# A change to a kernel

A Trainium2 kernel in raw Bass for eight cores. Each change is traced through the code before it is run; then its result is given, and at the end why.

## The inputs

From the reference program:

~~~python
D_MODEL = 1024
BATCH = 8
SEQ = 2048
DEPTH = 1
DEC_BATCH = 32
DEC_SEQ = 1
PAST_LEN = 16384
HEAD_DIM = 64
A_HEADS = 8
A_GROUPS = ((128, 1), (512, 4), (2048, 16))
A_WIDTH = A_HEADS * HEAD_DIM
B_HEADS = D_MODEL // HEAD_DIM
B_WIDTH = B_HEADS * HEAD_DIM
DECAY_LORA = 64
AAA_LORA = 64
GATE_LORA = 160
D_FF = -(-8 * D_MODEL // (3 * 256)) * 256
ROPE_THETA = 10000.0
NORM_EPS = 1e-6
GN_EPS = 64e-5
STREAM_BLOCK = 128
A_COLS = len(A_GROUPS) * 3 * A_WIDTH
SHIFT_COLS = 3 * B_WIDTH + DECAY_LORA + AAA_LORA + GATE_LORA
IN_COLS = A_COLS + SHIFT_COLS + 2 * D_MODEL
def setup_inputs(seed: int = 0) -> dict:
    key = jax.random.key(seed)
    ks = jax.random.split(key, 32)
    nrm = jax.random.normal
    buf_lens = [min(w, PAST_LEN) for (w, _) in A_GROUPS]
    return {
        'x_prompt': nrm(ks[0], (BATCH, SEQ, D_MODEL), jnp.float32),
        'x_sample': nrm(ks[1], (DEC_BATCH, DEC_SEQ, D_MODEL), jnp.float32),
        'cache_kv_g1': nrm(ks[2], (DEPTH, DEC_BATCH, buf_lens[0], 2, A_HEADS, HEAD_DIM), jnp.float32),
        'cache_kv_g2': nrm(ks[3], (DEPTH, DEC_BATCH, buf_lens[1], 2, A_HEADS, HEAD_DIM), jnp.float32),
        'cache_kv_g3': nrm(ks[4], (DEPTH, DEC_BATCH, buf_lens[2], 2, A_HEADS, HEAD_DIM), jnp.float32),
        'state_shift': nrm(ks[5], (DEPTH, DEC_BATCH, SHIFT_COLS), jnp.float32),
        'state_wkv': 0.3 * nrm(ks[6], (DEPTH, DEC_BATCH, B_HEADS, HEAD_DIM, HEAD_DIM), jnp.float32),
        'norm_mix': 1.0 + 0.05 * nrm(ks[7], (DEPTH, D_MODEL), jnp.float32),
        'w_in': nrm(ks[8], (DEPTH, D_MODEL, IN_COLS), jnp.float32) * D_MODEL ** -0.5,
        'mu_shift': jax.random.uniform(ks[9], (DEPTH, SHIFT_COLS), jnp.float32),
        'w0': -1.0 + 0.5 * nrm(ks[10], (DEPTH, B_WIDTH), jnp.float32),
        'w2': 0.5 * nrm(ks[11], (DEPTH, DECAY_LORA, B_WIDTH), jnp.float32) * DECAY_LORA ** -0.5,
        'a0': 0.1 * nrm(ks[12], (DEPTH, B_WIDTH), jnp.float32),
        'a2': 0.5 * nrm(ks[13], (DEPTH, AAA_LORA, B_WIDTH), jnp.float32) * AAA_LORA ** -0.5,
        'g2': nrm(ks[14], (DEPTH, GATE_LORA, B_WIDTH), jnp.float32) * GATE_LORA ** -0.5,
        'k_k': 0.85 + 0.05 * nrm(ks[15], (DEPTH, B_WIDTH), jnp.float32),
        'k_a': 1.0 + 0.05 * nrm(ks[16], (DEPTH, B_WIDTH), jnp.float32),
        'r_k': 0.1 * nrm(ks[17], (DEPTH, B_HEADS, HEAD_DIM), jnp.float32),
        'gn_w': 1.0 + 0.05 * nrm(ks[18], (DEPTH, B_WIDTH), jnp.float32),
        'gn_b': 0.02 * nrm(ks[19], (DEPTH, B_WIDTH), jnp.float32),
        'w_proj_a': nrm(ks[20], (DEPTH, A_WIDTH, D_MODEL), jnp.float32) * A_WIDTH ** -0.5,
        'w_proj_b': nrm(ks[21], (DEPTH, B_WIDTH, D_MODEL), jnp.float32) * B_WIDTH ** -0.5,
        'w_out': nrm(ks[22], (DEPTH, D_MODEL, D_MODEL), jnp.float32) * D_MODEL ** -0.5,
        'norm_ffn': 1.0 + 0.05 * nrm(ks[23], (DEPTH, D_MODEL), jnp.float32),
        'w_gate': nrm(ks[24], (DEPTH, D_MODEL, D_FF), jnp.float32) * D_MODEL ** -0.5,
        'w_up': nrm(ks[25], (DEPTH, D_MODEL, D_FF), jnp.float32) * D_MODEL ** -0.5,
        'w_down': nrm(ks[26], (DEPTH, D_FF, D_MODEL), jnp.float32) * D_FF ** -0.5,
        'norm_final': 1.0 + 0.05 * nrm(ks[27], (D_MODEL,), jnp.float32),
    }
~~~

## The kernel

This version passes the check below. Parts that the changes do not touch are left out, as marked.

~~~python
import numpy as np
from contextlib import ExitStack
import concourse.bass as bass
import concourse.mybir as mybir
from concourse.bass_utils import run_bass_kernel_spmd
F32 = mybir.dt.float32
BF16 = mybir.dt.bfloat16
ALU = mybir.AluOpType
AF = mybir.ActivationFunctionType
AX = mybir.AxisListType
D = 1024
T = 2048
NB = 16
# ... lines 14 to 20 left out
C0D = 0.6065306597126334
# ... lines 22 to 48 left out
    ss_, tt_ = np.arange(128)[:, None], np.arange(128)[None, :]
# ... lines 50 to 60 left out
    def by(self, *key):
        self.n += 1
        self.new[key] = self.n
        return self.sem, 1
    def to(self, *key):
        return self.sem, self.at[key] if self.at else 1
def build(tables):
# ... lines 68 to 121 left out
    with ExitStack() as st:
        def sem(name):
            return st.enter_context(nc.semaphore(name))
# ... lines 125 to 131 left out
        ps = st.enter_context(nc.psum_tensor("ps", [128, 4096], F32))
        pb = [ps[:, i * 512:(i + 1) * 512] for i in range(8)]
        pbh = [t_.bitcast(BF16) for t_ in pb]
        ident = sb(st, "ident", [128, 128], F32)
# ... lines 136 to 149 left out
            n.ss = sb(ph, tag + "ss", [128, 4 * (NB + 1)], F32)
# ... lines 151 to 201 left out
        Ws = Wr[:, 0:14592].rearrange("p (k c) -> p k c", k=8)
        hx = Wr[:, 15360:15424].rearrange("p (k s) -> p k s", k=8)
# ... lines 204 to 213 left out
            nA = norm_tiles(ph, "A", norm_mix_d, False, 6)
# ... lines 215 to 253 left out
            v.tensor_copy(out=hx, in_=hT[:, :, SC0:SC0 + 8]).then_inc(*V.by("hx"))
# ... lines 255 to 292 left out
        d_nr, d_nin, d_oa, d_spill = [sem(f"d_rows_out{i}") for i in range(3)], [sem(f"d_rows_in{i}") for i in range(3)], [sem(f"d_oa_out{i}") for i in range(2)], sem("d_spill")
# ... lines 294 to 795 left out
        NU, LAG_P, LAG_C, LAG_O = 32, 4, 5, 9
        DP, DV, DA, DG = count("DP"), count("DV"), count("DA"), count("DG")
        d_dc, d_dc2, d_dcp = sem("d_rwkv_const"), sem("d_rwkv_const2"), sem("d_rwkv_const_cast")
        d_hc, d_ob, d_wkvp = [sem(f"d_hchunk{i}") for i in range(2)], [sem(f"d_ob_out{i}") for i in range(2)], sem("d_wkvp_out")
        d_lwout, d_lwin, d_xgout, d_xgin = sem("d_lw_out"), sem("d_lw_in"), sem("d_xg_out"), sem("d_xg_in")
        dx = st.enter_context(ExitStack())
        praw = sb(dx, "praw", [128, 27, 8], F32)
        mu_c = sb(dx, "mu_c", [128, 27], F32)
        omm_c = sb(dx, "omm_c", [128, 27], F32)
        cols8 = sb(dx, "cols8", [128, 5, 8], F32)
        gnc = sb(dx, "gnc", [128, 2, 8], F32)
        hw0, ha0, c2ka, hrk = [sb(dx, n_, [128, 8], F32) for n_ in ("hw0", "ha0", "c2ka", "hrk")]
        w2a2 = sb(dx, "w2a2", [128, 1024], F32)
        g2a = sb(dx, "g2a", [128, 1024], F32)
        g2b = sb(dx, "g2b", [32, 1024], F32)
        bo2 = sb(dx, "bo2", [128, 2], F32)
# ... lines 812 to 816 left out
        cst = sb(dx, "cst", [128, 4], F32)
        with ExitStack() as ph2:
# ... lines 819 to 825 left out
            lw = sb(ph2, "lw", [128, 512], F32)
            rr, kq, kk, kk2, dec, al, kf = [sb(ph2, n_, [128, 512], F32) for n_ in ("rr", "kq", "kk", "kk2", "dec", "al", "kf")]
            gam = sb(ph2, "gam", [128, 4, 129], F32)
            dinv = sb(ph2, "dinv", [128, 8], F32)
# ... lines 830 to 836 left out
            Vt2 = [sb(ph2, f"Vt2{i}", [128, 8, 64], BF16) for i in range(2)]
# ... lines 838 to 843 left out
            Mtm = sb(ph2, "Mtm", [128, 4, 64], F32)
            M0 = [sb(ph2, f"M0{i}", [128, 4, 64], BF16) for i in range(4)]
            ysb = sb(ph2, "ysb", [128, 512], F32)
            yc = [sb(ph2, f"yc{i}", [128, 4, 512], F32) for i in range(2)]
            var = sb(ph2, "var", [128, 4, 8], F32)
            rstd = [sb(ph2, f"rstd{i}", [128, 4, 8], F32) for i in range(2)]
            bv = sb(ph2, "bv", [128, 512], F32)
            so = sb(ph2, "so", [128, 512], F32)
            ob = [Wr[:, 14592:15104], sb(ph2, "ob1", [128, 512], BF16)[:]]
        E0, E1, C0_, C1, C2 = 0, 1, 5, 6, 7
        S01 = ps[:, 1024:2048].rearrange("p (g s t) -> p g s t", g=8, s=2)
        S2 = pb[4]
        def wide(lt):
            return 32 if lt == 14 else 128
# ... lines 858 to 867 left out
        first_tile = {}
# ... lines 869 to 881 left out
        def D_pool(p):
            p.memset(carry[:], 0.0).then_inc(*DG.by("carry0"))
            p.wait_ge(*DG.to("carry0"))
            def normed(o):
                oa, og = o % 4, o // 4
                v4 = yc[og % 2][:, :, oa * 128:(oa + 1) * 128].rearrange("p b (h i) -> p b h i", h=2)
                p.wait_ge(*DV.to("rstd", og))
                p.tensor_tensor(out=v4, in0=v4, in1=rstd[og % 2][:, :, 2 * oa:2 * oa + 2].unsqueeze(3).broadcast_to([128, 4, 2, 64]), op=ALU.mult).then_inc(*DG.by("yn", o))
            for i, (e, lt) in enumerate(order):
                hh, n, a_, _ = unit(e)
# ... lines 892 to 904 left out
                if lt == 8 + a_:
                    cg = e // 4
# ... lines 907 to 910 left out
                    p.wait_ge(*DA.to("ginv", e))
                    p.wait_ge(*DV.to("k2", e))
                    p.tensor_tensor(out=Kf[cg % 2][:, a_, :], in0=kf[:], in1=dec[:], op=ALU.mult).then_inc(*DG.by("KT", e))
                if hh == 0 and n == 3 and lt == 8 + a_:
                    p.wait_ge(*DP.to("proj", e, lt))
                    for q in range(3):
                        src = A_COLS + q * 1024 + 512 + a_ * 128
# ... lines 918 to 924 stand in the diff
                if i < 4:
                    cols = slice(i // 2 * 512, (i // 2 + 1) * 512)
                    dst, src = ((Wpa, w_pa_d), (Wpb, w_pb_d))[i % 2]
                    p.dma_start(out=dst[:, :, cols], in_=src.rearrange("(kc p) c -> p kc c", p=128)[:, :, cols]).then_inc(d_e1, 16)
                elif i < 8:
                    cols = slice((i - 4) * 512, (i - 3) * 512)
# ... lines 931 to 934 left out
            p.wait_ge(d_dcp, 64)
        def D_sync(s):
# ... lines 937 to 943 stand in the diff
                    for i in range(2):
                        s.wait_ge(d_oa[i], 16 * NB // 2)
                    s.dma_start(out=hc1[0][:], in_=hT_d[:, :, 0:512]).then_inc(d_in[0][0], 16)
                    s.dma_start(out=qc1[0][:], in_=qT_d[:, :, 0:512]).then_inc(d_in[0][1], 16)
                if t % 4 == 0 and cg < 7:
                    if t:
                        s.wait_ge(*DP.to("proj", t - 1, 11))
# ... lines 951 to 964 left out
                if t >= LAG_O:
                    o = t - LAG_O
                    oh, on, oa, _ = unit(o)
# ... lines 968 to 978 left out
        def D_tensor(pe):
            def mm(out, lhsT, rhs, start=True, stop=True):
                return pe.matmul(out, lhsT=lhsT, rhs=rhs, start=start, stop=stop, skip_group_check=True)
            def hv(hp):
                return slice(hp * 64, (hp + 1) * 64)
            def proj(e, lt, bk):
                cg = e // 4
                for kc in range(8):
                    ins = mm(pb[bk][0:wide(lt), :], Ws[:, kc, lt * 128:lt * 128 + wide(lt)], hc[cg % 2][:, kc, :], kc == 0, kc == 7)
                ins.then_inc(*DP.by("proj", e, lt))
            def grams(p, src, key):
                cg, q = p // 4, p % 4
                for j in range(2):
                    tok = slice(q * 128 + j * 64, q * 128 + j * 64 + 64)
                    for a_ in range(4):
                        for hp in range(2):
                            ins = mm(S01[hv(hp), j * 4 + a_, :, :], src[cg % 2][hv(hp), a_, tok], AR[cg % 3][hv(hp), a_, :, tok])
                ins.then_inc(*DP.by(key, p))
            def step(p, k):
                for g in range(8):
                    for hp in range(2):
                        lo = slice(0 if k < 5 else 1, 1 if k == 1 else 2)
                        ins = mm(S01[hv(hp), g, lo, :], Lt[hv(hp), g, :], NW[hv(hp), g, lo, :] if k > 1 else G1[p % 2][hv(hp), g, lo, :])
                ins.then_inc(*DP.by("NW", p, k))
                if k < 6:
                    for g in range(8):
                        for hp in range(2):
                            ins = mm(S2[hv(hp), g * 64:(g + 1) * 64], NW[hv(hp), g, 0, :] if k > 1 else G1[p % 2][hv(hp), g, 0, :], Lt[hv(hp), g, :])
                    ins.then_inc(*DP.by("L", p, k))
            def rhs_rows(c, j):
                cg, q, b_ = c // 4, c % 4, c % 2
                if j == 0:
                    pe.wait_ge(*DV.to("W", c, 5))
                tok = slice(q * 128 + j * 64, q * 128 + j * 64 + 64)
                for a_ in range(4):
                    for hp in range(2):
                        mm(pb[C0_][hv(hp), a_ * 64:(a_ + 1) * 64], G2[b_][hv(hp), j * 4 + a_, 0, :], Vt2[b_][hv(hp), j * 4 + a_, :], a_ == 0, False)
                if j:
                    pe.wait_ge(*DV.to("M0", c, 0))
                elif c % 16:
# ... lines 1019 to 1031 left out
            def state(c, j):
                b_ = c % 2
                for a_ in range(4):
                    for hp in range(2):
                        mm(pb[C1][hv(hp), a_ * 64:(a_ + 1) * 64], BK[b_][hv(hp), 1, j * 4 + a_, :], Vt2[b_][hv(hp), j * 4 + a_, :], j == 0 and a_ == 0, False)
                pe.wait_ge(*DA.to("U", c, j))
                for a_ in range(4):
                    for hp in range(2):
                        ins = mm(pb[C1][hv(hp), a_ * 64:(a_ + 1) * 64], BK[b_][hv(hp), 0, j * 4 + a_, :], Uu[j][hv(hp), a_, :], False, a_ == 3)
                ins.then_inc(*DP.by("M", c, j))
            def outputs(c, s_):
                cg, q, b_ = c // 4, c % 4, c % 2
                for a_ in range(4):
                    for k in range(3):
                        for hp in range(2):
                            j = hp ^ s_
                            tok = slice(q * 128 + j * 64, q * 128 + j * 64 + 64)
                            lhsT, rhs = ((AR[cg % 3][hv(hp), a_, 1, tok], M0[2 * (c % 2) + j][hv(hp), a_, :]),
                                         (G1[b_][hv(hp), j * 4 + a_, 1, :], Uu[j][hv(hp), a_, :]),
                                         (G2[b_][hv(hp), j * 4 + a_, 1, :], Vt2[b_][hv(hp), j * 4 + a_, :]))[k]
                            ins = mm(pb[C2][hv(j), a_ * 128 + hp * 64:a_ * 128 + hp * 64 + 64], lhsT, rhs, k == 0, k == 2)
                ins.then_inc(*DP.by("y", c, s_))
            pe.wait_ge(d_dc, 64)
            pe.wait_ge(d_dcp, 64)
            for t in range(NU + LAG_O):
                e, p, c, o = t, t - LAG_P, t - LAG_C, t - LAG_O
                if t == LAG_C:
                    pe.wait_ge(d_dc2, 64)
# ... lines 1060 to 1065 stand in the diff
                    if n == 0:
                        if hh == 0 and a_ == 0:
# ... lines 1068 to 1094 stand in the diff
                        pe.wait_ge(*DV.to("A", p + 3))
                        pe.wait_ge(*DG.to("KT", p + 3))
                    if p:
                        pe.wait_ge(*DV.to("W", p - 1, 5))
                    grams(p, Bf, "G1")
                if isC:
                    if c:
                        pe.wait_ge(*DA.to("U", c - 1, 1))
                    rhs_rows(c, 0)
                if isO:
                    if c - 1 < NU:
                        pe.wait_ge(*DV.to("yc", c - 1))
                        if c % 16 == 0:
                            pe.wait_ge(*DV.to("wkvp", c - 1))
                    else:
# ... lines 1110 to 1137 stand in the diff
                    if isE and n == 3:
# ... lines 1139 to 1153 stand in the diff
                    else:
# ... lines 1155 to 1172 stand in the diff
                        pe.wait_ge(*(DV.to("A", NU - 1) if e == NU else DA.to("BK", p - 1)))
                    bkt = pbh[E1].rearrange("p (s g t) -> p s g t", s=2, g=8)
                    for s_, src in enumerate((Bf, Kf)):
                        for j in range(2):
                            tok = slice(q * 128 + j * 64, q * 128 + j * 64 + 64)
                            for ap in range(4):
# ... lines 1179 to 1192 stand in the diff
                    for j in range(2):
                        tok = slice(q * 128 + j * 64, q * 128 + j * 64 + 64)
                        for ap in range(4):
                            for hp in range(2):
# ... lines 1197 to 1230 stand in the diff
                    else:
                        pe.wait_ge(*DA.to("dec", e))
                    for b_ in range(4):
                        for hp in range(2):
# ... lines 1235 to 1250 stand in the diff
                    for ap in range(4):
                        ins = pe.transpose(pb[C2][0:64, ap * 128:(ap + 1) * 128], Mst[:, ap, :], ident[:])
                    ins.then_inc(*DP.by("wkvp", c))
        def D_scalar(a):
            for t in range(NU + LAG_O):
                e, p, c = t, t - LAG_P, t - LAG_C
                isE, isP, isC = e < NU, 0 <= p < NU, 0 <= c < NU
                hh, n, a_, cg = unit(e)
                def shifted(lt):
                    i = first_tile[e, lt]
                    ct, bk = gct(hh, lt), dict(tiles_of(e))[lt]
                    a.wait_ge(*DP.to("proj", e, lt))
                    if i >= 2:
                        a.wait_ge(*DV.to("mix", *order[i - 2]))
                        a.wait_ge(*DG.to("save", *order[i - 2]))
                    a.activation(out=tmix[i % 2][0:wide(lt), 1:513], in_=pb[bk][0:wide(lt), :], func=AF.Identity, scale=mu_c[0:wide(lt), ct:ct + 1]).then_inc(*DA.by("tmix", e, lt))
                if isE:
# ... lines 1268 to 1291 stand in the diff
                if isE:
                    shifted(4 + a_)
                if isC:
# ... lines 1295 to 1347 stand in the diff
                    if c == 16:
                        a.wait_ge(d_wkvp, 16)
                    a.activation(out=ysb[:], in_=yc[cc % 2][:, q, :], func=AF.Square, scale=0.125).then_inc(*DA.by("ysq", c))
                    if q == 3:
                        a.wait_ge(*DV.to("var", c))
                        a.activation(out=rstd[cc % 2][:], in_=var[:], func=AF.Sqrt, bias=cst[:, 1:2]).then_inc(*DA.by("std", cc))
        def evac_NL(a, p, k):
            if k < 5:
                a.wait_ge(*DP.to("L", p, k))
                a.copy(out=NW[:, :, 0, :], in_=S01[:, :, 0, :]).then_inc(*DA.by("N", p, k))
            else:
                a.wait_ge(*DP.to("L", p, k))
            a.copy(out=Lt[:].rearrange("p g t -> p (g t)"), in_=S2[:, :]).then_inc(*DA.by("L", p, k))
        def D_vector(v):
            def tt_(out, in0, in1, op=ALU.mult):
                return v.tensor_tensor(out=out, in0=in0, in1=in1, op=op)
            def settled(*key):
                v.wait_ge(*DV.to(*key))
# ... lines 1366 to 1377 left out
            maskG8 = maskG[:].rearrange("p (s t) -> p s t", s=2).unsqueeze(1).broadcast_to([128, 8, 2, 64])
            maskL8 = maskL[:].unsqueeze(1).broadcast_to([128, 8, 64])
            eye8 = eye2.unsqueeze(1).broadcast_to([128, 8, 64])
            for t in range(NU + LAG_O):
                e, p, c, o = t, t - LAG_P, t - LAG_C, t - LAG_O
                isE, isP, isC, isO = e < NU, 0 <= p < NU, 0 <= c < NU, o >= 0
                hh, n, a_, cg = unit(e)
                oh, on, oa, og = unit(o)
# ... lines 1386 to 1389 left out
                def mix(lt, dst):
                    i = first_tile[e, lt]
                    w_, ct, bk = wide(lt), gct(hh, lt), dict(tiles_of(e))[lt]
                    v.wait_ge(*DA.to("tmix", e, lt))
                    v.wait_ge(*DG.to("restore", e, lt))
                    v.scalar_tensor_tensor(out=dst, in0=pb[bk][0:w_, :], scalar=omm_c[0:w_, ct:ct + 1], in1=tmix[i % 2][0:w_, 0:512], op0=ALU.mult, op1=ALU.add).then_inc(*DV.by("mix", e, lt))
                if 0 <= c - 1 < NU:
                    v.wait_ge(*DA.to("ysq", c - 1))
                    v.tensor_reduce(out=var[:, (c - 1) % 4, :], in_=ysb[:].rearrange("p (h i) -> p h i", h=8), axis=AX.X, op=ALU.add).then_inc(*DV.by("var", c - 1))
                    if c % 4 == 0:
                        v.wait_ge(*DA.to("std", c // 4 - 1))
                        v.reciprocal(out=rstd[(c // 4 - 1) % 2][:], in_=rstd[(c // 4 - 1) % 2][:]).then_inc(*DV.by("rstd", c // 4 - 1))
                    if c % 16 == 0:
                        v.wait_ge(*DP.to("wkvp", c - 1))
                        settled("var", c - 1)
                        v.tensor_copy(out=ysb[0:64, :], in_=pb[C2][0:64, :]).then_inc(*DV.by("wkvp", c - 1))
                if isC and c % 16 == 0:
                    v.memset(Mst[:], 0.0).then_inc(*DV.by("Mst0", c))
# ... lines 1408 to 1425 stand in the diff
                    tt_(G1[p % 2][:], S01, maskG8).then_inc(*DV.by("G1", p))
                if isO:
                    v.wait_ge(*DP.to("bonus", o))
                    tt_(bv[:], pb[C2][:, :], Vf[og % 3][:, oa, :]).then_inc(*DV.by("bv", o))
                if isE:
                    mix(4 + a_, kq[:])
# ... lines 1432 to 1447 stand in the diff
                    v.scalar_tensor_tensor(out=so[:], in0=pb[C2][:, :], scalar=gnc[:, 0, 4 * oh + oa:4 * oh + oa + 1], in1=bv[:], op0=ALU.mult, op1=ALU.add).then_inc(*DV.by("so", o))
                if isE:
                    v.wait_ge(*DA.to("dec", e))
# ... lines 1451 to 1460 stand in the diff
                    tt_(Mtm[:].rearrange(fl), pb[C1][:, 0:256], Mst[:].rearrange(fl), ALU.add).then_inc(*DV.by("Mtm", c))
                    settled("Mtm", c)
# ... lines 1463 to 1493 stand in the diff
                        v.wait_ge(d_ob[o % 2], 16 * (o // 2))
                    settled("so", o)
                    v.scalar_tensor_tensor(out=ob[o % 2], in0=so[:], scalar=gnc[:, 1, 4 * oh + oa:4 * oh + oa + 1], in1=pb[C2][:, :], op0=ALU.add, op1=ALU.mult).then_inc(*DV.by("ob", o))
                if isP:
# ... lines 1498 to 1509 stand in the diff
                    v.wait_ge(*DP.to("y", c, 1))
                    v.tensor_reduce(out=var[:, q, :], in_=y8, axis=AX.X, op=ALU.add).then_inc(*DV.by("ym", c))
                    settled("ym", c)
# ... lines 1513 to 1520 stand in the diff
            v.tensor_tensor(out=dst, in0=S01[:, :, 1, :], in1=NW[:, :, 1, :], op=ALU.add).then_inc(*DV.by("W", p, k))
        XP, XV, XA = count("XP"), count("XV"), count("XA")
        d_xin, d_xshift, d_xs, d_xsn = sem("d_x_in"), sem("d_shift_out"), sem("d_wkvs_out"), sem("d_wkvs_in")
# ... lines 1524 to 1580 left out
        def X_tensor(pe, i):
            def mm(out, lhsT, rhs, start=True, stop=True):
                return pe.matmul(out, lhsT=lhsT, rhs=rhs, start=start, stop=stop, skip_group_check=True)
# ... lines 1584 to 1648 left out
            def tt_(out, in0, in1, op=ALU.mult):
                return v.tensor_tensor(out=out, in0=in0, in1=in1, op=op)
            def settled(*key):
                v.wait_ge(*XV.to(*key))
# ... lines 1653 to 1673 left out
                v.tensor_scalar(out=xm[0:32, 26, :], in0=xm[0:32, 26, :], scalar1=0.5, scalar2=0.5, op0=ALU.mult, op1=ALU.add).then_inc(*XV.by("xg"))
# ... lines 1675 to 1690 left out
                v.scalar_tensor_tensor(out=X5[:, :, 3, :], in0=sx[:], scalar=1.0, in1=k_, op0=ALU.add, op1=ALU.mult).then_inc(*XV.by("k2"))
# ... lines 1692 to 1697 left out
                v.tensor_scalar(out=kax[:], in0=ps4(96), scalar1=1e-24, scalar2=None, op0=ALU.max).then_inc(*XV.by("ssmax"))
# ... lines 1699 to 2081 left out
~~~

## The check

Each version is built for the chip and then run in the instruction-level simulator with its race detector on. The run must end, and the outputs must be finite and agree with the reference within bounds. A version can fail by a data race, a semaphore race, a deadlock, NaN or inf, wrong values, a read of memory that it has not written, or a refusal by the build. The simulator fills memory that was never written with NaN and refuses most reads of bytes that still belong to an earlier tile.

## Change 1, to the kernel above

~~~diff
--- before.py
+++ after.py
@@ -918,7 +918,7 @@
                         p.dma_start(out=Ws[:, :, q * 512 + a_ * 128:q * 512 + (a_ + 1) * 128], in_=w_in_v[:, :, src:src + 128]).then_inc(d_ws[a_], 16)
             p.wait_ge(*DP.to("proj", NU - 1, 11))
             p.wait_ge(*DP.to("D2", NU - 1))
-            p.wait_ge(*DV.to("A", NU - 1))
+            p.wait_ge(*DV.to("rk", NU - 1))
             p.wait_ge(*DG.to("KT", NU - 1))
             for i, o in enumerate(range(NU - LAG_O, NU)):
                 normed(o)
@@ -937,7 +937,7 @@
             for t in range(NU + LAG_O):
                 hh, n, a_, cg = unit(t)
                 if t == NU + LAG_C:
-                    s.wait_ge(*DV.to("A", NU - 1))
+                    s.wait_ge(*DV.to("rk", NU - 1))
                     s.wait_ge(*DG.to("KT", NU - 1))
                     s.wait_ge(*DP.to("gate", 27))
                     s.wait_ge(*DV.to("Mst", NU - 1))
@@ -1060,6 +1060,7 @@
                 isE, isP, isC, isO = e < NU, 0 <= p < NU, 0 <= c < NU, o >= 0
                 hh, n, a_, cg = unit(e)
                 oh, on, oa, og = unit(o)
+                cp, q = p // 4, p % 4
                 if isE:
                     if a_ == 0:
                         pe.wait_ge(d_hc[cg % 2], 16 * (cg // 2 + 1))
@@ -1068,27 +1069,18 @@
                             pe.wait_ge(d_ws[4], 64)
                         elif hh:
                             pe.wait_ge(d_ws[a_], 48)
-                    if n == 3:
-                        lts = [a_, 4 + a_, 8 + a_] + ([12, 13, 14] if hh == 0 and a_ == 0 else [])
-                        if a_:
-                            pe.wait_ge(*DA.to("praw", e - 1, 4 if e == 13 else 2))
-                        pe.wait_ge(*DV.to("ssmax", e - 1))
-                        for i, lt in enumerate(lts):
-                            for kc in range(8):
-                                ins = mm(pb[C1][0:wide(lt), 272 + 8 * i:280 + 8 * i], Ws[:, kc, lt * 128:lt * 128 + wide(lt)], hx[:, kc, :], kc == 0, kc == 7)
-                        ins.then_inc(*DP.by("praw", e))
-                    if a_ == 0 and hh == 0:
+                    if (e, 12) in first_tile:
                         if e:
                             pe.wait_ge(*DV.to("A", e - 1))
                         proj(e, 12, E1)
-                    if a_ == 2 and hh == 0:
+                    if (e, 13) in first_tile:
                         pe.wait_ge(*DV.to("A", e - 1))
                         proj(e, 13, E1)
-                        pe.wait_ge(*(DA.to("Vt2", p - 1) if p >= 1 else DA.to("al", e - 1)))
+                        pe.wait_ge(*(DA.to("Vt2", p - 1) if p >= 1 else DV.to("mix", e - 1, 8 + a_ - 1)))
                         proj(e, 14, E0)
                         pe.wait_ge(*DV.to("mix", e, 14))
                     elif e:
-                        pe.wait_ge(*(DA.to("Vt2", p - 1) if p >= 1 else DA.to("al", e - 1)))
+                        pe.wait_ge(*(DA.to("Vt2", p - 1) if p >= 1 else DV.to("mix", e - 1, 8 + (a_ - 1) % 4)))
                     proj(e, a_, E0)
                 if isP:
                     if p % 4 == 0:
@@ -1110,28 +1102,42 @@
                         pe.wait_ge(*DV.to("ob", o - 1))
                     mm(pb[C2][:, :], bonesb[:], rk[og % 3][:, oa, :]).then_inc(*DP.by("bonus", o))
                 if isE:
-                    if a_ == 0 and hh == 0:
+                    if (e, 12) in first_tile:
                         pe.wait_ge(*DV.to("mix", e, 12))
-                    elif a_ == 2 and hh == 0:
+                    elif (e, 13) in first_tile:
                         pe.wait_ge(*DV.to("mix", e, 13))
                     else:
                         pe.wait_ge(*DV.to("A", e - 1))
                     proj(e, 4 + a_, E1)
+                if isP:
+                    pe.wait_ge(*DV.to("G1", p))
+                    grams(p, Kf, "G2")
                 if isC:
                     solve_rows(c, 0)
                 if isP:
                     if p:
                         pe.wait_ge(*DA.to("L", p - 1, 5))
-                    cp, q = p // 4, p % 4
                     for j in range(2):
                         tok = slice(q * 128 + j * 64, q * 128 + j * 64 + 64)
                         for ap in range(4):
                             for hp in range(2):
                                 ins = mm(S2[hv(hp), (j * 4 + ap) * 64:(j * 4 + ap + 1) * 64], AR[cp % 3][hv(hp), ap, 0, tok], Bf[cp % 2][hv(hp), ap, tok])
                     ins.then_inc(*DP.by("L0", p))
-                if isE:
-                    pe.wait_ge(*DV.to("mix", e, a_))
-                    proj(e, 8 + a_, E0)
+                if isO:
+                    pe.wait_ge(*DV.to("bv", o))
+                    pe.wait_ge(*DG.to("yn", o))
+                    for b_ in range(4):
+                        ins = pe.transpose(pb[C2][:, b_ * 128:(b_ + 1) * 128], yc[og % 2][:, b_, oa * 128:(oa + 1) * 128], ident[:])
+                    ins.then_inc(*DP.by("yT", o))
+                if isE and n == 3:
+                    lts = [a_, 4 + a_, 8 + a_] + ([12, 13, 14] if hh == 0 and a_ == 0 else [])
+                    if a_:
+                        pe.wait_ge(*DA.to("praw", e - 1, 4 if e == 13 else 2))
+                    pe.wait_ge(*DV.to("ssmax", e - 1))
+                    for i, lt in enumerate(lts):
+                        for kc in range(8):
+                            ins = mm(pb[C1][0:wide(lt), 272 + 8 * i:280 + 8 * i], Ws[:, kc, lt * 128:lt * 128 + wide(lt)], hx[:, kc, :], kc == 0, kc == 7)
+                    ins.then_inc(*DP.by("praw", e))
                 if isC:
                     if c:
                         pe.wait_ge(*(DV.to("ssmax", t - 1) if t <= NU else DV.to("Mtm", c - 1)))
@@ -1139,15 +1145,11 @@
                         pe.wait_ge(*DA.to("praw", e, 4 if e == 12 else 2))
                     state(c, 0)
                 if isP:
-                    pe.wait_ge(*DV.to("G1", p))
-                    grams(p, Kf, "G2")
-                if isO:
-                    pe.wait_ge(*DV.to("bv", o))
-                    pe.wait_ge(*DG.to("yn", o))
-                    for b_ in range(4):
-                        ins = pe.transpose(pb[C2][:, b_ * 128:(b_ + 1) * 128], yc[og % 2][:, b_, oa * 128:(oa + 1) * 128], ident[:])
-                    ins.then_inc(*DP.by("yT", o))
+                    pe.wait_ge(*DV.to("G2", p))
+                    pe.wait_ge(*DV.to("L0", p))
+                    step(p, 1)
                 if isE:
+                    pe.wait_ge(*DV.to("mix", e, a_))
                     pe.wait_ge(*DV.to("mix", e, 4 + a_))
                     if hh:
                         pe.wait_ge(d_lwin, 16 * (n + 1))
@@ -1155,18 +1157,35 @@
                         pe.wait_ge(*DA.to("lw", e - a_))
                     ac = slice((4 * hh + a_) * 128, (4 * hh + a_ + 1) * 128)
                     mm(pb[E1][:, :], w2a2[0:64, ac], lw[0:64, :]).then_inc(*DP.by("dec", e))
+                    mm(pb[E0][:, :], w2a2[64:128, ac], lw[64:128, :]).then_inc(*DP.by("al", e))
                 if isC:
                     rhs_rows(c, 1)
                 if isP:
-                    pe.wait_ge(*DV.to("G2", p))
-                    pe.wait_ge(*DV.to("L0", p))
-                    step(p, 1)
+                    pe.wait_ge(*DV.to("W", p, 0))
+                    pe.wait_ge(*DA.to("L", p, 1))
+                    step(p, 2)
                 if isE:
-                    pe.wait_ge(*DV.to("mix", e, 8 + a_))
-                    mm(pb[E0][:, :], w2a2[64:128, ac], lw[64:128, :]).then_inc(*DP.by("al", e))
+                    pe.wait_ge(*DA.to("al", e))
+                    proj(e, 8 + a_, E0)
                 if isC:
                     solve_rows(c, 1)
                 if isP:
+                    pe.wait_ge(*DV.to("W", p, 1))
+                    pe.wait_ge(*DA.to("L", p, 2))
+                    step(p, 3)
+                if isC:
+                    state(c, 1)
+                if isO:
+                    pe.wait_ge(*DV.to("so", o))
+                    if oh:
+                        pe.wait_ge(d_xgin, 32 * (on + 1))
+                    oc = slice((4 * oh + oa) * 128, (4 * oh + oa + 1) * 128)
+                    mm(pb[C2][:, :], g2a[:, oc], xg[og % 3][:], True, False)
+                    mm(pb[C2][:, :], g2b[:, oc], xh[og % 3][:], False, True).then_inc(*DP.by("gate", o))
+                if isP:
+                    pe.wait_ge(*DV.to("W", p, 2))
+                    pe.wait_ge(*DA.to("L", p, 3))
+                    step(p, 4)
                     if isE:
                         pe.wait_ge(*DA.to("dec", e))
                     else:
@@ -1179,14 +1198,26 @@
                                 for hp in range(2):
                                     ins = pe.transpose(bkt[hv(hp), s_, j * 4 + ap, :], src[cp % 2][hv(hp), ap, tok], identb[hv(hp), hv(hp)])
                     ins.then_inc(*DP.by("BK", p))
-                    pe.wait_ge(*DV.to("W", p, 0))
-                    pe.wait_ge(*DA.to("L", p, 1))
-                    step(p, 2)
+                if isE:
+                    pe.wait_ge(*DA.to("kk2", e))
+                    if isC:
+                        pe.wait_ge(*DV.to("Mtm", c))
+                    for b_ in range(4):
+                        ins = mm(pb[C1][:, 256 + 2 * b_:258 + 2 * b_], kk2[:, b_ * 128:(b_ + 1) * 128], bo2[:])
+                    ins.then_inc(*DP.by("ss", e))
+                if isP:
+                    pe.wait_ge(*DV.to("W", p, 3))
+                    pe.wait_ge(*DA.to("L", p, 4))
+                    step(p, 5)
                 if isC:
-                    state(c, 1)
+                    if isO:
+                        pe.wait_ge(*DV.to("ob", o))
+                    elif c:
+                        pe.wait_ge(*DV.to("yc", c - 1))
+                    outputs(c, 0)
                 if isP:
                     if isE:
-                        pe.wait_ge(*DA.to("al", e))
+                        pe.wait_ge(*DV.to("mix", e, 8 + a_))
                     else:
                         pe.wait_ge(*DA.to("Vt2", p - 1))
                     vtt = pbh[E0].rearrange("p (g t) -> p g t", g=16)
@@ -1197,34 +1228,6 @@
                                 ins = pe.transpose(vtt[hv(hp), j * 4 + ap, :], Vf[cp % 3][hv(hp), ap, tok], identb[hv(hp), hv(hp)])
                     ins.then_inc(*DP.by("Vt2", p))
                 if isE:
-                    pe.wait_ge(*DA.to("kk2", e))
-                    if isC:
-                        pe.wait_ge(*DV.to("Mtm", c))
-                    for b_ in range(4):
-                        ins = mm(pb[C1][:, 256 + 2 * b_:258 + 2 * b_], kk2[:, b_ * 128:(b_ + 1) * 128], bo2[:])
-                    ins.then_inc(*DP.by("ss", e))
-                if isP:
-                    pe.wait_ge(*DV.to("W", p, 1))
-                    pe.wait_ge(*DA.to("L", p, 2))
-                    step(p, 3)
-                if isO:
-                    pe.wait_ge(*DV.to("so", o))
-                    if oh:
-                        pe.wait_ge(d_xgin, 32 * (on + 1))
-                    oc = slice((4 * oh + oa) * 128, (4 * oh + oa + 1) * 128)
-                    mm(pb[C2][:, :], g2a[:, oc], xg[og % 3][:], True, False)
-                    mm(pb[C2][:, :], g2b[:, oc], xh[og % 3][:], False, True).then_inc(*DP.by("gate", o))
-                if isP:
-                    pe.wait_ge(*DV.to("W", p, 2))
-                    pe.wait_ge(*DA.to("L", p, 3))
-                    step(p, 4)
-                if isC:
-                    if isO:
-                        pe.wait_ge(*DV.to("ob", o))
-                    elif c:
-                        pe.wait_ge(*DV.to("yc", c - 1))
-                    outputs(c, 0)
-                if isE:
                     pe.wait_ge(*DV.to("D2", e))
                     if isP:
                         pe.wait_ge(*DA.to("BK", p))
@@ -1235,16 +1238,12 @@
                             ins = mm(pb[E1][hv(hp), b_ * 128:(b_ + 1) * 128], dinv[:, 2 * b_ + hp:2 * b_ + hp + 1].broadcast_to([128, 64]), ident[:])
                     ins.then_inc(*DP.by("D2", e))
                 if isP:
-                    pe.wait_ge(*DV.to("W", p, 3))
-                    pe.wait_ge(*DA.to("L", p, 4))
-                    step(p, 5)
+                    pe.wait_ge(*DV.to("W", p, 4))
+                    pe.wait_ge(*DA.to("L", p, 5))
+                    step(p, 6)
                 if isC:
                     pe.wait_ge(*DP.to("y", c, 0))
                     outputs(c, 1)
-                if isP:
-                    pe.wait_ge(*DV.to("W", p, 4))
-                    pe.wait_ge(*DA.to("L", p, 5))
-                    step(p, 6)
                 if isC and c % 16 == 15:
                     pe.wait_ge(*DV.to("Mst", c))
                     pe.wait_ge(*DV.to("yc", c))
@@ -1268,24 +1267,18 @@
                     if e == 0:
                         a.wait_ge(d_dc, 64)
                         a.wait_ge(*DV.to("cst"))
-                    if a_ == 0 and hh == 0:
+                    if (e, 12) in first_tile:
                         shifted(12)
-                        a.wait_ge(*DV.to("mix", e, 12))
-                        a.activation(out=lw[0:64, :], in_=lw[0:64, :], func=AF.Tanh).then_inc(*DA.by("lw", e))
-                    if a_ == 2 and hh == 0:
+                    if (e, 13) in first_tile:
                         shifted(13)
                         shifted(14)
                         a.wait_ge(*DV.to("mix", e, 14))
                         a.activation(out=xg[cg % 3][:], in_=xg[cg % 3][:], func=AF.Tanh, scale=0.5).then_inc(*DA.by("xg", e))
                         a.activation(out=xh[cg % 3][:], in_=xh[cg % 3][:], func=AF.Tanh, scale=0.5).then_inc(*DA.by("xh", e))
-                    if n == 3:
-                        a.wait_ge(*DP.to("praw", e))
-                        for i in range(3):
-                            a.copy(out=praw[:, i * 8 + 4 * hh + a_, :], in_=pb[C1][:, 272 + 8 * i:280 + 8 * i]).then_inc(*DA.by("praw", e, i))
-                        if hh == 0 and a_ == 0:
-                            a.copy(out=praw[:, 24:26, :], in_=pb[C1][:, 296:312].rearrange("p (i s) -> p i s", i=2)).then_inc(*DA.by("praw", e, 3))
-                            a.copy(out=praw[0:32, 26, :], in_=pb[C1][0:32, 312:320]).then_inc(*DA.by("praw", e, 4))
                     shifted(a_)
+                    if (e, 12) in first_tile:
+                        a.wait_ge(*DV.to("mix", e, 12))
+                        a.activation(out=lw[0:64, :], in_=lw[0:64, :], func=AF.Tanh).then_inc(*DA.by("lw", e))
                 if isC:
                     a.wait_ge(*DP.to("R", c, 0))
                     a.copy(out=Rh[:].rearrange("p a i -> p (a i)"), in_=pb[C0_][:, 0:256]).then_inc(*DA.by("R", c, 0))
@@ -1295,53 +1288,61 @@
                     a.wait_ge(*DP.to("U", c, 0))
                     a.copy(out=Uu[0][:].rearrange("p a i -> p (a i)"), in_=pb[C0_][:, 256:512]).then_inc(*DA.by("U", c, 0))
                 if isE:
-                    shifted(8 + a_)
+                    if n == 3:
+                        a.wait_ge(*DP.to("praw", e))
+                        for i in range(3):
+                            a.copy(out=praw[:, i * 8 + 4 * hh + a_, :], in_=pb[C1][:, 272 + 8 * i:280 + 8 * i]).then_inc(*DA.by("praw", e, i))
+                        if hh == 0 and a_ == 0:
+                            a.copy(out=praw[:, 24:26, :], in_=pb[C1][:, 296:312].rearrange("p (i s) -> p i s", i=2)).then_inc(*DA.by("praw", e, 3))
+                            a.copy(out=praw[0:32, 26, :], in_=pb[C1][0:32, 312:320]).then_inc(*DA.by("praw", e, 4))
                     a.wait_ge(*DV.to("mix", e, 4 + a_))
                     if e:
                         a.wait_ge(*DP.to("ss", e - 1))
                         a.wait_ge(*DV.to("A", e - 1))
                     a.activation(out=kk2[:], in_=kq[:], func=AF.Square, scale=cols8[:, 2, 4 * hh + a_:4 * hh + a_ + 1]).then_inc(*DA.by("kk2", e))
-                    a.activation(out=kk[:], in_=kq[:], func=AF.Copy, scale=cols8[:, 2, 4 * hh + a_:4 * hh + a_ + 1]).then_inc(*DA.by("kk", e))
+                if isP:
+                    evac_NL(a, p, 1)
+                if isE:
                     a.wait_ge(*DP.to("dec", e))
                     if e:
                         a.wait_ge(*DV.to("BT", e - 1))
                         a.wait_ge(*DG.to("KT", e - 1))
                     a.activation(out=dec[:], in_=pb[E1][:, :], func=AF.Tanh, scale=0.5, bias=hw0[:, 4 * hh + a_:4 * hh + a_ + 1]).then_inc(*DA.by("dec", e))
+                    a.wait_ge(*DP.to("al", e))
+                    a.activation(out=al[:], in_=pb[E0][:, :], func=AF.Tanh, scale=0.5, bias=ha0[:, 4 * hh + a_:4 * hh + a_ + 1]).then_inc(*DA.by("al", e))
+                if isP:
+                    evac_NL(a, p, 2)
                 if isC:
                     a.wait_ge(*DP.to("R", c, 1))
                     a.copy(out=Rh[:].rearrange("p a i -> p (a i)"), in_=pb[C0_][:, 0:256]).then_inc(*DA.by("R", c, 1))
-                if isP:
-                    evac_NL(a, p, 1)
                 if isE:
-                    a.wait_ge(*DP.to("al", e))
+                    a.wait_ge(*DA.to("al", e))
                     if e:
-                        a.wait_ge(*DV.to("BT", e - 1))
-                    a.activation(out=al[:], in_=pb[E0][:, :], func=AF.Tanh, scale=0.5, bias=ha0[:, 4 * hh + a_:4 * hh + a_ + 1]).then_inc(*DA.by("al", e))
-                    a.wait_ge(*DA.to("al", e))
+                        a.wait_ge(*DV.to("rk", e - 1))
                     a.activation(out=kf[:], in_=al[:], func=AF.Identity, scale=cols8[:, 3, 4 * hh + a_:4 * hh + a_ + 1], bias=c2ka[:, 4 * hh + a_:4 * hh + a_ + 1]).then_inc(*DA.by("kf", e))
+                    shifted(8 + a_)
                 if isC:
                     a.wait_ge(*DP.to("U", c, 1))
                     a.copy(out=Uu[1][:].rearrange("p a i -> p (a i)"), in_=pb[C0_][:, 256:512]).then_inc(*DA.by("U", c, 1))
                 if isP:
-                    a.wait_ge(*DP.to("BK", p))
-                    a.copy(out=BK[p % 2][:].rearrange("p s g t -> p (s g t)"), in_=pbh[E1]).then_inc(*DA.by("BK", p))
+                    evac_NL(a, p, 3)
                 if isE:
                     a.wait_ge(*DV.to("cs", e, 3))
                     d4 = dec[:].rearrange("p (b t) -> p b t", b=4)
                     a.activation(out=gam[:, :, 1:129], in_=d4, func=AF.Exp, scale=-C0D / 2).then_inc(*DA.by("gam", e))
                     a.activation(out=gC[cg % 3][:, a_, :], in_=d4[:, :, 127], func=AF.Exp, scale=-C0D / 2).then_inc(*DA.by("gC", e))
-                if isP:
-                    evac_NL(a, p, 2)
+                    a.wait_ge(*DA.to("gC", e))
+                    a.activation(out=dec[:], in_=dec[:], func=AF.Exp, scale=C0D / 2, bias=cst[:, 0:1]).then_inc(*DA.by("ginv", e))
+                if isP:
+                    evac_NL(a, p, 4)
+                if isE:
+                    a.activation(out=kk[:], in_=kq[:], func=AF.Copy, scale=cols8[:, 2, 4 * hh + a_:4 * hh + a_ + 1]).then_inc(*DA.by("kk", e))
+                if isP:
+                    a.wait_ge(*DP.to("BK", p))
+                    a.copy(out=BK[p % 2][:].rearrange("p s g t -> p (s g t)"), in_=pbh[E1]).then_inc(*DA.by("BK", p))
+                    evac_NL(a, p, 5)
                     a.wait_ge(*DP.to("Vt2", p))
                     a.copy(out=Vt2[p % 2][:].rearrange("p g t -> p (g t)"), in_=pbh[E0][:, 0:512]).then_inc(*DA.by("Vt2", p))
-                if isE:
-                    a.wait_ge(*DA.to("gC", e))
-                    a.activation(out=dec[:], in_=dec[:], func=AF.Exp, scale=C0D / 2, bias=cst[:, 0:1]).then_inc(*DA.by("ginv", e))
-                if isP:
-                    evac_NL(a, p, 3)
-                    evac_NL(a, p, 4)
-                if isP:
-                    evac_NL(a, p, 5)
                 if isC:
                     q, cc = c % 4, c // 4
                     a.wait_ge(*DV.to("yc", c))
@@ -1408,18 +1409,19 @@
                     v.memset(M0[2 * (c % 2)][:], 0.0).then_inc(*DV.by("Mzero", c))
                     settled("Mzero", c)
                 if isE:
-                    if a_ == 0 and hh == 0:
+                    if (e, 12) in first_tile:
                         if e:
                             v.wait_ge(*DP.to("al", e - 1))
                             v.wait_ge(d_lwout, 16 * n)
                         mix(12, lw[:])
-                    if a_ == 2 and hh == 0:
+                    if (e, 13) in first_tile:
                         if n == 3:
                             v.wait_ge(d_xgout, 96)
                         mix(13, xg[cg % 3][:])
                         mix(14, xh[cg % 3][:])
                     if e:
                         v.wait_ge(*DG.to("KT", e - 1))
+                        settled("rk", e - 1)
                     mix(a_, rr[:])
                 if isP:
                     v.wait_ge(*DP.to("G1", p))
@@ -1432,16 +1434,13 @@
                 if isP:
                     v.wait_ge(*DP.to("L0", p))
                     tt_(Lt[:], S2[:, :].rearrange("p (g t) -> p g t", g=8), maskL8).then_inc(*DV.by("L0", p))
+                    v.wait_ge(*DP.to("G2", p))
+                    tt_(G2[p % 2][:], S01, maskG8).then_inc(*DV.by("G2", p))
                     settled("G1", p)
                     tt_(NW[:, :, 1, :], G1[p % 2][:, :, 0, :], eye8, ALU.add).then_inc(*DV.by("W", p, 0))
-                if isE:
-                    mix(8 + a_, Vf[cg % 3][:, a_, :])
                 if isC:
                     v.wait_ge(*DP.to("M", c, 0))
                     tt_(M0[2 * (c % 2) + 1][:].rearrange("p a i -> p (a i)"), pb[C1][:, 0:256], Mst[:].rearrange("p a i -> p (a i)"), ALU.add).then_inc(*DV.by("M0", c, 0))
-                if isP:
-                    v.wait_ge(*DP.to("G2", p))
-                    tt_(G2[p % 2][:], S01, maskG8).then_inc(*DV.by("G2", p))
                 if isO:
                     v.wait_ge(*DP.to("yT", o))
                     settled("bv", o)
@@ -1451,10 +1450,12 @@
                     for b_ in range(4):
                         blk = slice(b_ * 128, (b_ + 1) * 128)
                         v.tensor_tensor_scan(out=dec[:, blk], data0=cst[:, 3:4].broadcast_to([128, 128]), data1=dec[:, blk], initial=0.0, op0=ALU.add, op1=ALU.add).then_inc(*DV.by("cs", e, b_))
-                    v.wait_ge(*DA.to("kf", e))
-                    settled("mix", e, 4 + a_)
-                    tt_(kf[:], kq[:], kf[:]).then_inc(*DV.by("k2", e))
-                    settled("k2", e)
+                if isP:
+                    evac_W(v, p, 1)
+                if isE:
+                    mix(8 + a_, Vf[cg % 3][:, a_, :])
+                if isP:
+                    evac_W(v, p, 2)
                 if isC:
                     v.wait_ge(*DP.to("M", c, 1))
                     fl = "p a i -> p (a i)"
@@ -1463,31 +1464,6 @@
                     gcb = gC[c // 4 % 3][:, :, c % 4:c % 4 + 1].broadcast_to([128, 4, 64])
                     tt_(M0[2 * ((c + 1) % 2)][:], Mtm[:], gcb).then_inc(*DV.by("M0", c, 1))
                     tt_(Mst[:], Mtm[:], gcb).then_inc(*DV.by("Mst", c))
-                if isP:
-                    evac_W(v, p, 1)
-                if isE:
-                    v.wait_ge(*DP.to("ss", e))
-                    v.tensor_scalar(out=dinv[:], in0=pb[C1][:, 256:264], scalar1=1e-24, scalar2=None, op0=ALU.max).then_inc(*DV.by("ssmax", e))
-                    settled("ssmax", e)
-                    v.reciprocal(out=dinv[:], in_=dinv[:]).then_inc(*DV.by("D2", e))
-                    if e == 0:
-                        for i in range(2):
-                            v.wait_ge(d_oa[i], 16 * NB // 2)
-                    v.scalar_tensor_tensor(out=rk[cg % 3][:, a_, :], in0=rr[:], scalar=hrk[:, 4 * hh + a_:4 * hh + a_ + 1], in1=kf[:], op0=ALU.mult, op1=ALU.mult).then_inc(*DV.by("rk", e))
-                if isP:
-                    evac_W(v, p, 2)
-                if isE:
-                    if a_ == 2 and hh == 0:
-                        v.wait_ge(*DA.to("xh", e))
-                        v.tensor_scalar(out=xg[cg % 3][:], in0=xg[cg % 3][:], scalar1=0.5, scalar2=0.5, op0=ALU.mult, op1=ALU.add).then_inc(*DV.by("xg", e))
-                        v.tensor_scalar(out=xh[cg % 3][:], in0=xh[cg % 3][:], scalar1=0.5, scalar2=0.5, op0=ALU.mult, op1=ALU.add).then_inc(*DV.by("xh", e))
-                    v.wait_ge(*DA.to("kk", e))
-                    v.scalar_tensor_tensor(out=al[:], in0=al[:], scalar=1.0, in1=kk[:], op0=ALU.add, op1=ALU.mult).then_inc(*DV.by("B0", e))
-                    v.wait_ge(*DA.to("gam", e))
-                    v4_ = "p (b t) -> p b t"
-                    v.wait_ge(*DA.to("ginv", e))
-                    settled("B0", e)
-                    tt_(Bf[cg % 2][:, a_, :], al[:], dec[:]).then_inc(*DV.by("BT", e))
                 if isO:
                     v.wait_ge(*DP.to("gate", o))
                     if o >= 2:
@@ -1498,12 +1474,30 @@
                     evac_W(v, p, 3)
                 if isE:
                     v.wait_ge(*DP.to("ss", e))
+                    v.tensor_scalar(out=dinv[:], in0=pb[C1][:, 256:264], scalar1=1e-24, scalar2=None, op0=ALU.max).then_inc(*DV.by("ssmax", e))
+                    settled("ssmax", e)
+                    v.reciprocal(out=dinv[:], in_=dinv[:]).then_inc(*DV.by("D2", e))
+                    v.wait_ge(*DA.to("kf", e))
+                    settled("mix", e, 4 + a_)
+                    tt_(kf[:], kq[:], kf[:]).then_inc(*DV.by("k2", e))
+                    v4_ = "p (b t) -> p b t"
+                    v.wait_ge(*DA.to("kk", e))
+                    v.wait_ge(*DA.to("gam", e))
+                    v.wait_ge(*DP.to("ss", e))
                     v.scalar_tensor_tensor(out=kk2[:].rearrange(v4_, b=4), in0=kk[:].rearrange(v4_, b=4), scalar=-1.0, in1=gam[:, :, 0:128], op0=ALU.mult, op1=ALU.mult).then_inc(*DV.by("A0", e))
+                if isP:
+                    evac_W(v, p, 4)
+                if isE:
                     v.wait_ge(*DP.to("D2", e))
                     settled("A0", e)
                     tt_(AR[cg % 3][:, a_, 0, :], kk2[:], pb[E1][:, :]).then_inc(*DV.by("A", e))
-                if isP:
-                    evac_W(v, p, 4)
+                    v.scalar_tensor_tensor(out=al[:], in0=al[:], scalar=1.0, in1=kk[:], op0=ALU.add, op1=ALU.mult).then_inc(*DV.by("B0", e))
+                if isP:
+                    evac_W(v, p, 5)
+                if isE:
+                    v.wait_ge(*DA.to("ginv", e))
+                    settled("B0", e)
+                    tt_(Bf[cg % 2][:, a_, :], al[:], dec[:]).then_inc(*DV.by("BT", e))
                 if isC:
                     cc, q = c // 4, c % 4
                     y8 = pb[C2][:, :].rearrange("p (h i) -> p h i", h=8)
@@ -1513,8 +1507,16 @@
                     if c >= 8 and q == 0:
                         v.wait_ge(*DP.to("yT", c - 5))
                     v.scalar_tensor_tensor(out=yc[cc % 2][:, q, :].rearrange("p (h i) -> p h i", h=8), in0=var[:, q, :].unsqueeze(2).broadcast_to([128, 8, 64]), scalar=-1.0 / 64, in1=y8, op0=ALU.mult, op1=ALU.add).then_inc(*DV.by("yc", c))
-                if isP:
-                    evac_W(v, p, 5)
+                if isE:
+                    settled("k2", e)
+                    if e == 0:
+                        for i in range(2):
+                            v.wait_ge(d_oa[i], 16 * NB // 2)
+                    v.scalar_tensor_tensor(out=rk[cg % 3][:, a_, :], in0=rr[:], scalar=hrk[:, 4 * hh + a_:4 * hh + a_ + 1], in1=kf[:], op0=ALU.mult, op1=ALU.mult).then_inc(*DV.by("rk", e))
+                    if (e, 13) in first_tile:
+                        v.wait_ge(*DA.to("xh", e))
+                        v.tensor_scalar(out=xg[cg % 3][:], in0=xg[cg % 3][:], scalar1=0.5, scalar2=0.5, op0=ALU.mult, op1=ALU.add).then_inc(*DV.by("xg", e))
+                        v.tensor_scalar(out=xh[cg % 3][:], in0=xh[cg % 3][:], scalar1=0.5, scalar2=0.5, op0=ALU.mult, op1=ALU.add).then_inc(*DV.by("xh", e))
         def evac_W(v, p, k):
             v.wait_ge(*(DA.to("N", p, k + 1) if k < 4 else DP.to("NW", p, k + 1)))
             dst = NW[:, :, 1, :] if k < 5 else Wf[p % 2][:]
~~~

### Trace

1. The diff, hunk by hunk.
 - Pool tail and `D_sync` at t = 37: the final `A` wait becomes `rk`.
 - PE head: `cp, q` hoisted; tests become `(e, 12) in first_tile`; the E0 (bank 0) guard for p < 1 becomes `mix(e-1, 8+..)`.
 - PE middle: G2 grams, yT and praw move; `al` follows `dec`; `proj(e, 8+a_)` goes after `al`; `state(c,1)`, gate, BK, ss, `outputs(c,0)` and Vt2 are re-slotted between steps 1 to 6.
 - Scalar: lw tanh, praw, kk, BK and `shifted(8+a_)` move; kf waits `rk(e-1)`.
 - Vector: G2 goes early, mix 8 goes after `evac_W` 1, ss/k2/A0 after `evac_W` 3, A and B0 after `evac_W` 4, BT after `evac_W` 5, rk at the end.

2. E0 guard. For e = 1..4 (p < 1) the last user of bank 0 is now `proj(e-1, 8+a_)`. At e = 4, a_ = 0, `8 + (a_ - 1) % 4` is 11, and unit 3 has tile 11. At e = 2 with tile 13, `8 + a_ - 1` is 9, the tile of unit 1. From p = 1 on, `Vt2(p-1)` is last in bank 0 and is awaited. Within a trip the order is proj a_, al (after `mix(e, a_)`), proj 8 (after DA `al`), Vt2 (after `mix(e, 8+a_)`). Each writer follows the last reader, so bank 0 holds.

3. E1 (bank 1): proj 12 or 13, proj 4+a_, dec (after `mix 4+a_`), BK (after DA `dec`), D2 (after DA `BK`), then A reads it. The next trip waits `A(e-1)` before writing. That closes it.

4. S01 and S2 (banks 2 to 4). G1 waits `W(p-1,5)`; G2 waits DV `G1`; step 1 waits DV `G2` and `L0`. Step k waits `W(k-1-1)` and `L(k-1)` as printed: step 3 waits W1 and L2. `evac_W` for k < 4 waits DA `N(k+1)`, so Scalar and Vector do not read S01 together. Bank 4 is rewritten only after `L(p-1,5)`. No collision.

5. Could praw in C1 (bank 6) now clear bits under state? praw's start flag clears the bank, which the Trainium skill's PSUM page gives as the whole 2 KiB bank on the written quadrants. praw waits `ssmax(e-1)`, which Vector issues after `Mtm` of the same trip, so the old M has been read. `state(c,0)` waits `praw(e)` and opens its own group with `j == 0 and a_ == 0`. ss follows `state(c,1)` and `Mtm(c)`. Pool's reload of Ws waits `proj(e, 8+a_)`, and praw precedes that on PE. The place is sound.

6. Does a cycle arise? Vector mix 8 needs Scalar `shifted(8+a_)`, which needs `evac_NL` 2 (step 2: W0 and L1, both earlier) and proj 8 (DA `al`, earlier). `evac_W` 3 needs N4, hence step 4, after gate; gate needs `so`, earlier on Vector. ss on PE needs `Mtm`, ahead of ssmax. Step 5 needs W3 and L4; D2 needs BK, issued after kk on Scalar; step 6 needs W4 and L5. No cycle in printed lines. yT now precedes proj 8 and waits `yn`; Pool's call of `normed` in the loop is left out, so that edge stays open.

7. Moved scratch. kk is written after `cs(e,3)`, which Vector reaches after `B0(e-1)`. kq read late by kk is protected from the next mix 4, which waits a later Scalar `tmix`. al follows dec, which waited `BT(e-1)`. kf waits `rk(e-1)`, and dec had waited `KT(e-1)`. rr's next writer settles `rk(e-1)`. All have an edge.

8. Who waits for BT? BT writes `Bf[cg % 2][:, a_, :]`. Old Vector order: B0, BT, `evac_W` 3, A0, then A. New order: A, B0, `evac_W` 5, then
 `v.wait_ge(*DA.to("ginv", e))` ... `tt_(Bf[cg % 2][:, a_, :], al[:], dec[:]).then_inc(*DV.by("BT", e))`.
 DV is one counter, so the count for `A(e)` is now below the count for `BT(e)`, by B0, W5 and BT itself.

9. The reader. `grams(p, Bf, "G1")` loops `for a_ in range(4)` and takes `Bf[cg % 2][hv(hp), a_, tok]`, so it needs all four slots of the group, including a_ = 3 from `BT(p+3)`. At p % 4 == 0 it waits `DV.to("A", p + 3)`, `DG.to("KT", p + 3)` and, for p > 0, `DV.to("W", p - 1, 5)`. The trip is t = p + 4, so p + 3 is unit e-1, done in the trip just before.

10. First trip: p = 0, t = 4. PE has waited `mix(3, 11)` and perhaps `A(3)`, then `A(3)` and `KT(3)`. Pool's `KT(3)` waits `ginv(3)` and `k2(3)`; k2 is far ahead of BT on Vector. Nothing reaches `BT(3)`.
 Middle trip: p = 4, t = 8. `W(3,5)` is Vector's in trip 7, and its place is directly before `BT(7)`. The other waits are `Vt2(3)`, from Scalar, whose last Vector waits in trip 7 ahead of it are `cs(7,3)` and earlier, then `A(7)` and `KT(7)`. Again `BT(7)` is open.
 Last such trip: p = 28, t = 32. No unit runs; `A(31)`, `KT(31)`, `W(27,5)` all precede `BT(31)`.

11. Does any other edge carry it? dec on Scalar waits `BT(e-1)`, and PE hears of that only through DA `dec`, after G1 in the same trip. The `yc` waits on PE, which lie past BT on Vector, guard bonus, `outputs(c, 0)` and the `wkvp` transposes, and those come after G1. The d_hc load waits on PE's own proj. The hidden Pool lines before KT cannot be read, but the printed KT depends on k2, ginv and nothing of BT. So a PE read and a Vector write of the same SBUF bytes of `Bf` are unordered. For p % 4 != 0 the group's units were finished a trip or more earlier, so only group starts are exposed.

12. Weighing. The missing edge exists at p = 0, 4, ..., 28 and does not rest on timing: the awaited count is lower than BT's count. If the read came early it would meet bytes of an earlier tile at p = 0 and p = 4 or stale data later; the race detector is expected to object, at t = 4. The possible hang through `yn` rests on unseen lines. Forecast: a data race on `Bf` between Vector's BT and PE's G1 grams.

Verdict before the run: it fails with a data race (chance of passing: 6 in 100).

### Result

The version failed with a data race.

~~~text
RaceCondition: Single-core race (core 0)
READ(t94_Bf0) without proper synchronization with prior op WRITE(t94_Bf0) which is DVE instruction #767, but this READ is only synchronized with DVE instructions through #765.
Prior Instruction I-33105 : DVE TensorTensor out=[dt.bfloat16@t94_Bf0_set+1536:[[2048, 128], [1, 512]]] in=[dt.float32@t111_al_set:[[512, 128], [1, 512]], dt.float32@t110_dec_set:[[512, 128], [1, 512]]] op=AluOpType.mult  update:S[DV]++1
Current Instruction I-6795 :  PE Matmult out=[dt.float32@ps_set+1408:[[4096, 64], [1, 128]]] in=[dt.bfloat16@t91_AR0_set+3072:[[4096, 64], [512, 2], [1, 64]], dt.bfloat16@t94_Bf0_set+1536:[[2048, 64], [1, 64]]] start_tensor_calc=True stop_tensor_calc=True tile_size=(64, 64) tile_position=(0, 0) 
~~~

## Trying a fix

Steps 8 to 10 found this fault at p = 0. DVE #765 is `A(3)`; with no `evac_W` yet, `B0(3)` is #766 and `BT(3)` #767. Offset 1536 in `t94_Bf0` is slot `a_ = 3`. The group-start wait must count `BT(p + 3)`, which also covers `A`.

~~~diff
--- before.py
+++ after.py
@@ -1085,5 +1085,5 @@
                 if isP:
                     if p % 4 == 0:
-                        pe.wait_ge(*DV.to("A", p + 3))
+                        pe.wait_ge(*DV.to("BT", p + 3))
                         pe.wait_ge(*DG.to("KT", p + 3))
                     if p:
~~~

`BT(p + 3)` is the last of the four writes into the group, and `A(p + 3)` precedes it on Vector, so G1 gets both `Bf` and the part of `AR` that `A` writes. `BT` needs only `ginv`, `B0` and the previous trip's step 6, all reachable before PE's new trip, so no cycle comes from it. The remaining risk is the moved `yT`: if Pool's left-out lines issue `yn(o)` only after saving tile `8 + a_`, a deadlock could show at t = 9. Chance of passing: 80 in 100.

The patched version failed with a data race.

~~~text
RaceCondition: Single-core race (core 0)
READ(t135_Vt21) without proper synchronization with prior op WRITE(t135_Vt21) which is Activation instruction #1535, but this READ is only synchronized with Activation instructions through #1534.
Prior Instruction I-30480 : ACT TensorCopy out=[dt.bfloat16@t135_Vt21_set:[[512, 128], [1, 512]]] in=[dt.bfloat16@ps_set:[[8192, 128], [1, 512]]]  update:S[DA]++1
Current Instruction I-20584 :  PE Matmult out=[dt.float32@ps_set+2560:[[4096, 64], [1, 64]]] in=[dt.bfloat16@t135_Vt21_set:[[512, 64], [1, 64]], dt.bfloat16@t131_G21_set:[[1024, 64], [1, 64]]] start_tensor_calc=True stop_tensor_calc=False tile_size=(64, 64) tile_position=(0, 0) 
~~~

### A second try, on top of the first

The first fault is gone: the `Bf` race no longer shows, and another that it hid does. Bank 5 at offset 2560 is `C0_`, so the reader is `rhs_rows(c, 0)`, `j * 4 + a_` = 0, with odd `c`. Through t = 31, PE waits `Vt2(p - 1)`, which is `Vt2(c)`, before `proj(e, a_)`. From t = 32 that wait is gone and `W(c, 5)` remains. It reaches Scalar only through `L(c, 5)`, #1534. The change moved the `Vt2` copy, #1535, behind `evac_NL(a, p, 5)`, so c = 27 is exposed, and likewise c = 28 to 31. The repair must order each `Vt2(c)` before its first reader; a wait in `rhs_rows` at `j == 0` does so and keeps the new Scalar order. `BK` still precedes `L` 5.

~~~diff
--- before.py
+++ after.py
@@ -1010,4 +1010,5 @@
                 if j == 0:
                     pe.wait_ge(*DV.to("W", c, 5))
+                    pe.wait_ge(*DA.to("Vt2", c))
                 tok = slice(q * 128 + j * 64, q * 128 + j * 64 + 64)
                 for a_ in range(4):
~~~

`Vt2(c)` is a Scalar copy of the previous trip and needs only PE's transposes of that trip, so the wait cannot close a cycle. It also covers the later reads in `state` and `outputs`. The run reached about t = 32, so the steady trips and the feared `yn` edge did run. What remains is the drain after t = 32 and the next stage, whose left-out lines could rest on an order the change moved. Chance of passing: 84 in 100.

The patched version passed the check.

The run confirms both waits together in the simulator; nothing was run on a chip. The `Vt2` wait was not tested without the `BT` wait. The patch cures both faults and keeps the reordering. It rules out the overlaps that correctness forbids: G1 with `BT(p + 3)`, and `rhs_rows(c, 0)` with the copy `Vt2(c)`. The wait that is gone from t = 32 is the one ahead of `rhs_rows(c, 0)`; at t = 32 to 35 another wait on `Vt2(p - 1)` stands after it, too late for this read.

## Why change 1 failed

The deciding rule is from the code: DV is one counter, and a wait covers only increments up to its value. Before the change BT stood ahead of A on Vector, so a count reaching `A(p + 3)` had already counted BT, and the one wait protected both the part of `AR` that `A` writes and `Bf`.

The second fault follows the same rule on DA. `rhs_rows(c, 0)` waits for `W(c, 5)`, and that carries Scalar's count only up to `L(c, 5)`. Before the change the `Vt2` copy stood ahead of `evac_NL` 3, 4 and 5, so `L(c, 5)` had counted it. Afterwards only the E0 guard at the head of a trip ordered the copy, and that guard stands under `isE`. The drain has no units, so some wait ahead of `rhs_rows(c, 0)` there must reach the count of `Vt2(c)`.

A chip can be harmed: the Trainium skill's architecture page calls unsynced access by two engines to the same memory a real hazard. The wait on `KT(p + 3)` does not order `BT(p + 3)`, so stale `Bf` can be read there; whether it would be is not run.

The trace in hindsight. The forecast was right, by the true cause; steps 8 to 10 decided it.
Step 8, "by B0, W5 and BT itself": at the reported unit 3 there is no W5, so the gap is two.
Step 10, "all precede `BT(31)`": `KT(31)` is Pool's and is unordered with `BT(31)`; it merely carries no edge to it.
Step 11, "only through DA `dec`": by Scalar's route PE hears earlier, through `DA.to("al", e)` before `proj(e, 8 + a_, E0)`. Vector's own count reaches PE sooner still: `DV.to("G1", p)` before the G2 grams lies past `BT(e-1)`. Both come after the G1 grams, so neither orders the read.
The doubt about `yn` in step 6 rested on left-out lines; the patched version's run settles it in the simulator.
Missed: step 2 relied on the awaited `Vt2(p-1)` for bank 0, and no step asked what orders `rhs_rows` behind the moved copy when no unit runs. The run with the `BT` wait alone showed that race, and the added `DA.to("Vt2", c)` closes it.

To carry over. When a change reorders instructions on an engine whose waits share one counter, check for every wait that reaches that counter, directly or through another engine's wait, which reads and writes its count used to cover and whether a moved one has fallen behind it, even where the key that the wait names did not move; do so also at the first group and in the trips after the last unit.
